# A change to a kernel

A Trainium2 kernel in raw Bass. Each change is traced through the code before it is run; then its result is given, and at the end why.

## The inputs

From the reference program:

~~~python
D_MODEL = 1024
BATCH = 1
SEQ = 256
DEPTH = 1
HG_HEADS = 4
HG_KDIM = 128
HG_VDIM = 128
HG_WIDTH = HG_HEADS * HG_KDIM
CHUNK = 32
LRU_WIDTH = 512
LRU_BLOCKS = 8
LRU_BLOCK_DIM = LRU_WIDTH // LRU_BLOCKS
CONV_WIDTH = 4
LRU_C = 8.0
D_MIX = HG_WIDTH + LRU_WIDTH
D_IN = 4 * HG_WIDTH + 2 * LRU_WIDTH
D_FF = -(-8 * D_MODEL // (3 * 256)) * 256
EPS = 1e-6
D_MIX_2 = D_MODEL
HEAD_DIM = 64
RET_WIDTH = D_MIX_2 // 2
SB_WIDTH = D_MIX_2 - RET_WIDTH
N_RET_HEADS = RET_WIDTH // HEAD_DIM
N_SB_HEADS = SB_WIDTH // HEAD_DIM
RET_CHUNK = 128
SB_BLOCK = 128
ROPE_BASE = 10000.0
IN_COLS = 4 * RET_WIDTH + 3 * SB_WIDTH
N_KEYS = 128
N_EXPERTS = N_KEYS * N_KEYS
PEER_HEADS = 8
PEER_TOPK = 16
PEER_QDIM = 256
PEER_HALF = PEER_QDIM // 2
PEER_BLOCK = 128
_drawn_inputs = setup_inputs
def setup_inputs(seed=0):
    out = dict(first_inputs(seed))
    for name, value in second_inputs(seed + 1).items():
        if name != "x":
            out[name + "_2"] = value
    return out
def setup_inputs(seed=0):
    import zlib
    import numpy as np
    out = dict(_drawn_inputs(seed))
    spreads = {}
    factors = {'hg_norm_w': 3.828,
     'lru_ba': 38.463,
     'lru_bx': 24.39,
     'sb_q_gain_2': 2.954,
     'sb_k_gain_2': 2.955,
     'ffn_norm_w': 3.146}
    for name, (base, spread) in spreads.items():
        noise = np.random.default_rng([zlib.crc32(name.encode()), seed]).standard_normal(out[name].shape)
        drawn = base * np.exp(spread * noise) if base else spread * noise
        out[name] = __import__('jax').numpy.asarray(drawn.astype(out[name].dtype))
    for name, factor in factors.items():
        out[name] = (out[name] * factor).astype(out[name].dtype)
    return out
~~~

## The kernel

This version passes the check below. Parts that the changes do not touch are left out, as marked.

~~~python
import math
from contextlib import ExitStack
import numpy as np
import concourse.bass as bass
from concourse import mybir
ALU = mybir.AluOpType
ACT = mybir.ActivationFunctionType
F32 = mybir.dt.float32
F32R = mybir.dt.float32r
U32 = mybir.dt.uint32
I32 = mybir.dt.int32
AX_X = mybir.AxisListType.X
T = 256
D = 1024
KD = D // 128
FF = 2816
NF = FF // 128
CH = 32
NCH = T // CH
LRU_C = 8.0
EPS = 1e-6
SLOTS = 16
WS = 6
NEXP = 16384
NEG = -3.0e38
VEC = {}
_at = 0
for _name, _n in (("mix", 8), ("ffn", 8), ("fin", 8), ("n1", 8), ("n2", 8), ("conv", 16), ("convb", 4), ("ba", 4),
                  ("bx", 4), ("la", 4), ("lb0", 4), ("lb1", 4), ("hgn", 1), ("retg", 4), ("sbq", 1), ("sbk", 1),
                  ("sbo", 1), ("adab", 48), ("c", 8)):
    VEC[_name] = (_at, _n)
    _at += _n
NVEC = _at
CST = {}
# ... lines 35 to 39 left out
NCST = _at
def shape_constants():
    c = np.zeros((128, NCST), np.float32)
    def put(name, a):
        s, n = CST[name]
        c[:, s:s + n] = np.asarray(a, np.float32).reshape(128, n)
# ... lines 46 to 59 left out
    put("iota", np.tile(np.arange(16), (128, 1)))
# ... lines 61 to 71 left out
    def __init__(self, sem):
        self.sem, self.n, self.items, self.past = sem, 0, [], {}
    def wait(self, *tickets):
        for sem, v in tickets:
            if self.past.get(sem.num, 0) < v:
                self.past[sem.num] = v
                self.items.append(lambda e, sem=sem, v=v: e.wait_ge(sem, v))
    def quiet(self, fn, *tickets):
        self.wait(*tickets)
        self.items.append(fn)
    def do(self, fn, *tickets):
        self.wait(*tickets)
        self.n += 1
        self.items.append(lambda e: fn(e).then_inc(self.sem, 1))
        return self.sem, self.n
    def run(self, eng):
        for f in self.items:
            f(eng)
def build(nc, xT, vecs, cst, decay, pos, w_in, w_out, w_gu, w_down, ada, w_in2, w_out2, w_q, w_iv, w_sv, w_rv, subk, lru_w,
          peer_down, peer_up, out):
    ctx = ExitStack()
    with ctx:
        def sb(name, n, dt=F32):
            return ctx.enter_context(nc.sbuf_tensor(name, [128, n], dt))
        def sem(name):
            return ctx.enter_context(nc.semaphore(name))
        with nc.sbuf_tensor("ring_lo", [128, SLOTS * 1024], F32R) as ring_lo, \
                nc.sbuf_tensor("skip0", [128, 2 * 1024], F32), \
                nc.sbuf_tensor("more_lo", [128, 12 * 1024], F32R) as more_lo, \
                nc.sbuf_tensor("ahi", [128, 4 * T], F32R) as ahi, nc.sbuf_tensor("alo", [128, 4 * T], F32R) as alo:
            pass
        ring_sb = sb("ring_sb", SLOTS * 1024)
        NBLK = 14
# ... lines 105 to 118 left out
        stdt = sb("stdt", 512)
        small = sb("small", 256)
        idsb = sb("idsb", 256, U32)
        tiu = sb("tiu", 32, U32)
        bcu = sb("bcu", 16, U32)
        abu = sb("abu", 32, U32)
        pb = [ctx.enter_context(nc.psum_tensor(f"pb{i}", [128, 512], F32)) for i in range(8)]
        def blk(i, n=1024):
            return arena[:, i * 1024:i * 1024 + n]
        def v3(ap, m):
            return ap.rearrange("p (n m) -> p n m", m=m)
        def half(ap, i):
            return ap[:, i * 512:(i + 1) * 512]
        def one_(ap, h):
            return ap[:, h * T:(h + 1) * T]
        def c_(name):
            s, n = CST[name]
            return cs[:, s:s + n]
        def vc(name, j=0, n=1):
            s = VEC[name][0] + j
            return vv[:, s:s + n]
        P = Queue(sem("s_pe"))
        V = Queue(sem("s_dve"))
        A = Queue(sem("s_act"))
        G = Queue(sem("s_pool"))
        SY = Queue(sem("s_sp"))
# ... lines 145 to 149 left out
        def act(o, i, f, *t, **kw):
            return A.do(lambda e: e.activation(o, i, f, **kw), *t)
        def tt(o, a, b, op, *t):
            return V.do(lambda e: e.tensor_tensor(o, a, b, op), *t)
        def ts(o, a, s1, op0, *t, s2=None, op1=None):
            if op1 is None:
                return V.do(lambda e: e.tensor_scalar(o, a, s1, None, op0), *t)
            return V.do(lambda e: e.tensor_scalar(o, a, s1, s2, op0, op1), *t)
        def stt(o, a, s, b, op0, op1, *t):
            return V.do(lambda e: e.scalar_tensor_tensor(out=o, in0=a, scalar=s, in1=b, op0=op0, op1=op1), *t)
        def vcopy(o, i, *t):
            return V.do(lambda e: e.tensor_copy(o, i), *t)
        def recip(o, i, *t):
            return V.do(lambda e: e.reciprocal(o, i), *t)
        def mm(o, l, r, start, stop, *t, sig=False, skip=False):
            fn = lambda e: e.matmul(o, l, r, start=start, stop=stop, skip_group_check=skip)
            return P.do(fn, *t) if sig else P.quiet(fn, *t)
        def table(name):
            A.quiet(lambda e: e.preload_act_table_set(name))
        MUL, ADD, SUB, MAX, MIN = ALU.mult, ALU.add, ALU.subtract, ALU.max, ALU.min
        LNEXP, SIGM = "natural_log_exp_and_others", "sigmoid_and_others"
        readers = [[] for _ in range(8)]
        turn = [0]
        ringset = [[0, 1, 2, 3]]
        def bank(i=None):
            if i is None:
                i = ringset[0][turn[0] % len(ringset[0])]
                turn[0] += 1
            P.wait(*readers[i])
            readers[i] = []
            return i
        units, freed, place, nth, before = [], {}, [], [], []
        last, cyc = {}, [0]
        def unit(src, where=None):
            if where is None:
                where = cyc[0] % SLOTS
                cyc[0] += 1
            u = len(units)
            units.append(src)
            place.append(where)
            before.append(last.get(where))
            nth.append(1 if before[u] is None else nth[before[u]] + 1)
            last[where] = u
            return u
        def slot(u):
            return ring_sb[:, place[u] * 1024:(place[u] + 1) * 1024]
        def landed(u):
            return s_slot[place[u]], 16 * nth[u]
        groups, ngroup, nsplit = [], [0], [0]
        wsp, wfree = {}, [[] for _ in range(WS)]
        def split_unit(u):
            s = nsplit[0] % WS
            hi, lo = whi[:, s * 1024:(s + 1) * 1024], ring_lo[:, place[u] * 1024:(place[u] + 1) * 1024]
            th = act(hi, slot(u), ACT.Copy, landed(u), *wfree[s])
            q = V if nsplit[0] % 4 == 3 or u in U_wq[4:] else G
            tl = q.do(lambda e: e.tensor_tensor(lo, slot(u), hi.bitcast(F32), SUB), landed(u), th)
            wsp[u] = (s, hi, lo, th, tl)
            nsplit[0] += 1
        def used(u, tk):
            wfree[wsp[u][0]] = [tk]
            freed[u] = [tk]
            held[0] -= 1
        held = [0]
        def ahead(first=None, n=None):
            first = ngroup[0] if first is None else first
            for g in range(first, len(groups) if n is None else first + n):
                new = [u for u in groups[g] if u not in wsp]
                if held[0] + len(new) > WS:
                    break
                for u in new:
                    split_unit(u)
                held[0] += len(new)
        def take(us):
            assert groups[ngroup[0]] == us
            ngroup[0] += 1
            ahead(ngroup[0] - 1)
        class Halves:
            def __init__(self, hi, lo):
                self.hi, self.lo, self.th, self.tl = hi, lo, {}, {}
        X = Halves(lambda k: one_(xhi, k), lambda k: one_(xlo, k))
        def split_x(k, src, t, h=X, slot_k=None, free=()):
            j = k if slot_k is None else slot_k
            h.th[k] = act(h.hi(j), src, ACT.Copy, t, *free)
            h.tl[k] = V.do(lambda e: e.tensor_tensor(h.lo(j), src, h.hi(j).bitcast(F32), SUB), h.th[k], t, *free)
        def products(o, u, c, ks, h, hk, start, stop, sig, skip=False):
            s, hi, lo, th, tl = wsp[u]
            P.wait(th)
            for i, k in enumerate(ks):
                mm(o, hi[:, c(k)], h.hi(hk(k)), start and i == 0, False, h.th[k], skip=skip)
                mm(o, hi[:, c(k)], h.lo(hk(k)), False, False, h.tl[k], skip=skip)
            for i, k in enumerate(ks):
                last = i == len(ks) - 1
                tk = mm(o, lo[:, c(k)], h.hi(hk(k)), False, stop and last, tl, sig=sig and last, skip=skip)
            return tk
        kc = lambda k: slice(k * 128, (k + 1) * 128)
        same = lambda k: k
        steps = []
        def hooks(n=1):
            for _ in range(n):
                if steps:
                    steps.pop(0)()
        def gemm(us, fresh=False, mid=None):
            take(us)
            b = bank()
            if fresh:
                for k in range(KD):
                    for i, u in enumerate(us):
                        tk = products(one_(pb[b], i), u, kc, [k], X, same, k == 0 and i == 0, k == KD - 1, True, skip=True)
                for u in us:
                    used(u, tk)
                return b, tk
            for i, u in enumerate(us):
                tk = products(one_(pb[b], i), u, kc, range(KD), X, same, True, True, True)
                used(u, tk)
                if i == 0:
                    (mid or hooks)()
            return b, tk
        def gemm_tok(us4):
            bs = [bank(), bank()]
            for p in range(2):
                us = us4[2 * p:2 * p + 2]
                take(us)
                if p:
                    hooks()
                for i, u in enumerate(us):
                    s, hi, lo, th, tl = wsp[u]
                    P.wait(th)
                    for kk in range(2):
                        k, cols = 4 * p + 2 * i + kk, slice(kk * 512, (kk + 1) * 512)
                        for tile in range(2):
                            o, tok = pb[bs[tile]][:, :], slice(tile * 128, (tile + 1) * 128)
                            mm(o, X.hi(k)[:, tok], hi[:, cols], k == 0, False, X.th[k])
                            mm(o, X.lo(k)[:, tok], hi[:, cols], False, False, X.tl[k])
                            tk = mm(o, X.hi(k)[:, tok], lo[:, cols], False, k == KD - 1, tl, sig=True)
                    used(u, tk)
            return bs, tk
        for i in range(4):
            SY.quiet(lambda e, i=i: e.dma_start(half(hT, i), half(xT, i)).then_inc(s_x[i], 16))
        A.quiet(lambda e: e.dma_start(cs[:, :], cst).then_inc(s_ld[0], 16))
        A.quiet(lambda e: e.dma_start(vv[:, :], vecs).then_inc(s_ld[3], 16))
        posi = xn[:, 1024:1024 + T].bitcast(I32)
        A.quiet(lambda e: e.dma_start(posi, pos.to_broadcast([128, T])).then_inc(s_ld[2], 16))
        L_cst, L_pos, L_vec = (s_ld[0], 16), (s_ld[2], 16), (s_ld[3], 16)
        def pairs(us):
            for i in range(0, len(us), 2):
                groups.append(us[i:i + 2])
            return us
        U_f = pairs([unit(w_in[4 + i]) for i in range(4)])
        U_qq = pairs([unit(w_in[i]) for i in range(4)])
        U_lx = pairs([unit(w_in[16 + i]) for i in range(4)])
        U_lw = unit(lru_w)
        U_i = pairs([unit(w_iv[i]) for i in range(4)])
        U_lg = pairs([unit(w_in[20 + i]) for i in range(4)])
        U_g = pairs([unit(w_in[12 + i]) for i in range(4)])
        U_wo = pairs([unit(w_out[i]) for i in range(8)])
        U_gate, U_up, U_ada, U_dn, ada_at = [], [], [], [], []
        for j in range(NF + 2):
            if j < NF:
                U_gate.append(unit(w_gu[j]))
                U_up.append(unit(w_gu[NF + j]))
                groups.append([U_gate[j], U_up[j]])
            n = len(U_ada)
            for _ in range(min(48 - n, 3)):
                k, c = len(U_ada) // 6, len(U_ada) % 6
                U_ada.append(unit(ada[k * 128:(k + 1) * 128, c * 1024:(c + 1) * 1024]))
            ada_at.append(range(n, len(U_ada)))
            if j >= 2:
                U_dn.append(unit(w_down[j - 2]))
                if j < NF:
                    groups.append([U_dn[j - 2]])
        groups.append(U_dn[NF - 2:])
        U_sq = pairs([unit(w_in2[16 + i]) for i in range(4)])
        U_sk = pairs([unit(w_in2[20 + i]) for i in range(4)])
        U_sv = pairs([unit(w_sv[i]) for i in range(4)])
        U_rq = pairs([unit(w_in2[i]) for i in range(4)])
        U_rk = pairs([unit(w_in2[4 + i]) for i in range(4)])
        U_rv = pairs([unit(w_rv[i]) for i in range(4)])
        U_dec = [unit(decay[:, 0:1024]), unit(decay[:, 1024:2048])]
        U_rg = pairs([unit(w_in2[12 + i]) for i in range(4)])
        U_wo2 = pairs([unit(w_out2[i]) for i in range(8)])
        U_wq = pairs([unit(w_q[i], (cyc[0] + i % 8) % SLOTS) for i in range(16)])
        hk = lambda k: one_(hT, k)
        xk = lambda k: one_(xn, k)
        class Squares:
            def __init__(self, cols2=None):
                self.cols2, self.late, self.prev = cols2, None, {}
            def feed(self, k, t, free=()):
                s = 0 if k == 0 else 2 + (k - 1) % 6
                o = one_(sq, s)
                ta = act(o, hk(k), ACT.Square, t, *free, *self.prev.get(s, []))
                self.settle()
                self.late = (k, s, o, ta, free)
            def settle(self):
                if self.late is None:
                    return
                k, s, o, ta, free = self.late
                a1, a2 = one_(sq, 0), one_(sq, 1)
                self.late = None
                if k == KD - 1:
                    self.end = [ta]
                    if self.cols2 is not None:
                        self.end.append(ts(one_(sq, s + 1), o, self.cols2(k), MUL, ta, *self.prev[s + 1]))
                    return
                self.t = ta if k == 0 else tt(a1, a1, o, ADD, ta, self.t)
                if self.cols2 is not None:
                    if k == 0:
                        self.t = self.t2 = ts(a2, o, self.cols2(k), MUL, ta, *free)
                    else:
                        self.t2 = stt(a2, o, self.cols2(k), a2, MUL, ADD, ta, self.t2)
                self.prev[s] = [self.t] + ([self.t2] if self.cols2 is not None else [])
            def total(self):
                self.settle()
                self.b = bank()
                n = T if self.cols2 is None else 2 * T
                t = [self.t] if self.cols2 is None else [self.t, self.t2]
                mm(pb[self.b][:, 0:n], c_("ones"), sq[:, 0:n], True, False, *t)
                self.t = mm(pb[self.b][:, 0:n], c_("ones"), sq[:, 2 * T:2 * T + n], False, True, *self.end, sig=True)
            def rstd(self, free=()):
                self.total()
                t = act(stdt[:, 0:T], pb[self.b][:, 0:T], ACT.Ln, self.t, *free, scale=1.0 / D, bias=c_("eps"))
                readers[self.b] = [t]
                return t
        def inv_root(o, i, *t):
            return act(o, i, ACT.Exp, *t, scale=-0.5)
        def normed(squares, scale, shift, dst, t, t_free, h=X, full=False):
            def low(k, th):
                if shift is None:
                    return V.do(lambda e: e.tensor_tensor(h.lo(k), dst(k), h.hi(k).bitcast(F32), SUB), th, *t_free)
                return stt(h.lo(k), dst(k), shift(k), h.hi(k).bitcast(F32), ADD, SUB, th, *t_free)
            for k in range(KD):
                tk = stt(dst(k), hk(k), scale(k), t[0], MUL, MUL, t[1], *t_free)
                if shift is None:
                    h.th[k] = act(h.hi(k), dst(k), ACT.Copy, tk, *t_free)
                else:
# ... lines 384 to 398 left out
        t_pos = vcopy(cosT[:, :], posi, L_pos)
        normed(s0, lambda k: vc("mix", k), None, xk, (one_(rstd, 0), t_r0), (t_pos,))
        fin2 = small[:, 128:136]
        t_fin2 = tt(fin2, vc("fin", 0, 8), vc("fin", 0, 8), MUL)
        lbm, e0, e1, lbd, oml = (small[:, 4 * i:4 * i + 4] for i in range(5))
        sp, su, sp_acc, nsp = (small[:, 20 + 8 * i:24 + 8 * i] for i in range(4))
        cs8 = small[:, 52:60]
        w2_ = small[:, 60:64]
        t = tt(lbm, vc("lb0", 0, 4), vc("lb1", 0, 4), MAX)
        ta = tt(e0, vc("lb0", 0, 4), lbm, SUB, t)
        tb = tt(e1, vc("lb1", 0, 4), lbm, SUB, t)
        t_ = ts(sp, vc("la", 0, 4), -1.0, MUL)
        t_ = tt(su, vc("la", 0, 4), sp, MAX, t_)
        ta = act(e0, e0, ACT.Exp, ta)
        tb = act(e1, e1, ACT.Exp, tb)
# ... lines 414 to 418 left out
        def softplus_table():
# ... lines 420 to 428 left out
            t = ts(sp, sp, 0.0, MAX, t)
            t = stt(sp, sp_acc, 2.0, sp, MUL, ADD, t)
            return ts(nsp, sp, -LRU_C, MUL, t)
        def rope_tables():
            ang, kk_, rr_ = cosT[:, :], one_(stdt, 0), one_(stdt, 1)
            MAGIC = 12582912.0
            t = ts(ang, ang, c_("invf"), MUL, t_pos, t_r0)
            t = ts(kk_, ang, 1.0 / (2 * math.pi), MUL, t, s2=MAGIC, op1=ADD)
            t = ts(kk_, kk_, -MAGIC, ADD, t)
            c1 = 6.28125
            c2 = float(np.float32(round((2 * math.pi - c1) * 2 ** 21) / 2 ** 21))
            c3 = 2 * math.pi - c1 - c2
            for cc in (c1, c2, c3):
                t = stt(ang, kk_, -cc, ang, MUL, ADD, t)
            PI_ = 3.1415925
            t = ts(ang, ang, PI_, MIN, t, s2=-PI_, op1=MAX)
            t1 = act(sinT[:, :], ang, ACT.Sin, t)
            t2 = act(rr_, ang, ACT.Sin, t, scale=0.5)
            t = tt(rr_, rr_, rr_, MUL, t2)
            return [t1, ts(cosT[:, :], rr_, -2.0, MUL, t, t1, s2=1.0, op1=ADD)]
        sf, ff, kk, lf, bb, eb, kdec, qs, qdec, vtok, kstT, scT = (blk(i) for i in range(12))
        Sst = arena[:, 12 * 1024:14 * 1024]
        lx, xc, lg, gs = xn[:, 0:1024], xn[:, 1024:2048], bb, qs
        t_X = [*X.th.values(), *X.tl.values()]
        table(SIGM)
        t_z = V.do(lambda e: e.memset(scT, 0.0))
# ... lines 455 to 465 left out
        for i in range(2):
# ... lines 467 to 471 left out
            if i == 0:
                t_cs = act(cs8, vc("c", 0, 8), ACT.Sigmoid)
                t_c = tt(cs8, cs8, vc("c", 0, 8), MUL, t_cs)
        table(LNEXP)
        t_lf = act(lf, ff, ACT.Ln, *t_f)
# ... lines 477 to 488 left out
        for i in range(2):
# ... lines 490 to 492 left out
            for j in (2 * i, 2 * i + 1):
                tj = ts(one_(xc, j), one_(lx, j), vc("conv", 12 + j), MUL, t, *t_X, s2=vc("convb", j), op1=ADD)
                for tap in (2, 1, 0):
                    s = 3 - tap
                    tj = stt(xc[:, j * T + s:(j + 1) * T], lx[:, j * T:(j + 1) * T - s], vc("conv", tap * 4 + j),
                             xc[:, j * T + s:(j + 1) * T], MUL, ADD, tj)
                t_xc.append(tj)
# ... lines 500 to 511 left out
        for tile in range(2):
            b = bank(6 + tile)
            for h in range(4):
                s = slice(h * T + tile * 128, h * T + tile * 128 + 128)
                tk = mm(pb[b][:, h * 128:(h + 1) * 128], kdec[:, s], qdec[:, s], True, True, t_kd, t_qd, sig=True)
            t = V.do(lambda e, o=v3(half(scT, tile), 128), i=v3(pb[b][:, :], 128): e.copy_predicated(o, hgm, i), tk, t_z)
            readers[b] = [t]
# ... lines 519 to 525 left out
        for hp in range(2):
            b = bank(6 + hp)
            for hh in range(2):
                h = 2 * hp + hh
                for tile in range(2):
                    mm(pb[b][:, hh * T + tile * 128:hh * T + tile * 128 + 128],
                       vtok[:, tile * 512 + h * 128:tile * 512 + h * 128 + 128],
                       scT[:, tile * 512 + h * 128:tile * 512 + h * 128 + 128], hh == 0 and tile == 0, False,
                       t_sc[tile], t_v[tile], skip=True)
        t_S, t_in = [None] * NCH, [None] * NCH
        NS = 4
        def Sof(c):
            return Sst[:, (c % NS) * 512:(c % NS + 1) * 512]
        def state_step(c):
            b = bank(4 + c % 2)
            tile, r = c // 4, 32 * (c % 4)
            for h in range(4):
                tk = mm(pb[b][:, h * 128:(h + 1) * 128], kstT[r:r + 32, tile * 512 + h * 128:tile * 512 + h * 128 + 128],
                        vtok[r:r + 32, tile * 512 + h * 128:tile * 512 + h * 128 + 128], True, True,
                        t_kT[tile], t_v[tile], sig=h == 3)
            fr = [t_in[c + 1 - NS]] if c + 1 - NS >= 1 else []
            if c == 0:
                t = vcopy(Sof(1), pb[b][:, :], tk)
            else:
                for h in range(4):
                    hs = slice(h * 128, (h + 1) * 128)
                    t = stt(Sof(c + 1)[:, hs], Sof(c)[:, hs], eb[:, h * T + c * CH + CH - 1:h * T + c * CH + CH],
                            pb[b][:, hs], MUL, ADD, tk, t_S[c], t_eb, *fr)
            readers[b] = [t]
            t_S[c + 1] = t
        def inter_step(c):
            if c == 0:
                return
            for h in range(4):
                tk = mm(pb[6 + h // 2][:, (h % 2) * T + c * CH:(h % 2) * T + (c + 1) * CH],
                        Sof(c)[:, h * 128:(h + 1) * 128], qdec[:, h * T + c * CH:h * T + (c + 1) * CH],
                        False, c == NCH - 1, t_S[c], sig=h == 3, skip=True)
            t_in[c] = tk
        def lru_gates():
            t_r, t_ig = [], []
            for gi, (dst, bias, lst) in enumerate(((ff, "ba", t_r), (lf, "bx", t_ig))):
                for i in range(2):
                    b = bank()
                    for jj in range(2):
                        j = 2 * i + jj
                        tk = mm(one_(pb[b], jj), slot(U_lw)[:, (gi * 4 + j) * 128:(gi * 4 + j + 1) * 128],
                                one_(xc, j), True, True, landed(U_lw), t_xc[j], sig=True)
                    for jj in range(2):
                        j = 2 * i + jj
                        t = act(one_(dst, j), one_(pb[b], jj), ACT.Sigmoid, tk, t_k, t_lf, t_b, bias=vc(bias, j))
                        lst.append(t)
                    readers[b] = [t]
# ... lines 578 to 588 left out
        for i in range(2):
# ... lines 590 to 596 left out
            t = act(g_, g_, ACT.Tanh, t, scale=math.sqrt(2.0 / math.pi))
            t = stt(g_, g_, 1.0, x_, ADD, MUL, t)
            t_lg.append(ts(g_, g_, 0.5, MUL, t))
            inter_step(2 * i + 1)
# ... lines 601 to 603 left out
        t = tt(la_, a_, a_, MUL, t_a, t_th)
        t = stt(la_, la_, 1.0, th_, ADD, MUL, t)
        t = act(la_, la_, ACT.Sqrt, t)
        t_bi = tt(la_, la_, ig_, MUL, t, t_i)
# ... lines 608 to 622 left out
        M = Halves(X.hi, X.lo)
# ... lines 624 to 629 left out
        def hg_norm():
            for hp in range(2):
                b = bank(4 + hp)
                tk = mm(pb[b][:, :], c_("ones"), half(sq, hp), True, True, tq[hp], sig=True)
                t = act(half(stdt, 0), pb[b][:, :], ACT.Ln, tk, *tm[-1:], scale=1.0 / 128, bias=c_("eps"))
                readers[b] = [t]
                t = inv_root(half(rstd, 0), half(stdt, 0), t, *tm[-1:])
                t = stt(half(eb, hp), pb[6 + hp][:, :], vc("hgn"), half(rstd, 0), MUL, MUL, t, t_in[NCH - 1], tq[hp], *t_S[1:])
                readers[6 + hp] = [t]
                tm.append(t)
                t = tt(half(eb, hp), half(eb, hp), half(gs, hp), MUL, t, t_gs[hp])
                for k in (2 * hp, 2 * hp + 1):
                    split_x(k, one_(eb, k), t, M, free=(t_win,))
        def residual(us, h, first, squares, between, gate=None, free=()):
            rest = [k for k in range(KD) if k not in first]
            us = [us[2 * i:2 * i + 2] for i in range(4)]
            bs = []
            for i in range(3):
                take(us[i])
                bs.append(bank())
                for j, u in enumerate(us[i]):
                    products(one_(pb[bs[i]], j), u, kc, first, h, same, j == 0, False, False, skip=True)
                if i == 0:
                    between()
            for i in range(4):
                if i == 3:
                    take(us[3])
                    bs.append(bank())
                    for j, u in enumerate(us[3]):
                        products(one_(pb[bs[3]], j), u, kc, first, h, same, j == 0, False, False, skip=True)
                for j, u in enumerate(us[i]):
                    tk = products(one_(pb[bs[i]], j), u, kc, rest, h, same, False, True, True, skip=True)
                    used(u, tk)
                for j in range(2):
                    k = 2 * i + j
                    if gate is None:
                        tv = tt(hk(k), hk(k), one_(pb[bs[i]], j), ADD, tk)
                    else:
                        tv = stt(hk(k), one_(pb[bs[i]], j), gate(k), hk(k), MUL, ADD, tk)
                    squares.feed(k, tv, free)
                readers[bs[i]] = [tv]
                if i < 2:
                    ahead()
            return tk
        X.th, X.tl = {}, {}
        s1 = Squares()
        tp = residual(U_wo, M, [4, 5, 6, 7], s1, hg_norm, free=tm)
        t = s1.rstd()
        t = inv_root(one_(rstd, 0), one_(stdt, 0), t)
        normed(s1, lambda k: vc("ffn", k), None, xk, (one_(rstd, 0), t), (tp, t_y), h=X)
        accm, acch, accl = arena[:, 2 * 1024:8 * 1024], more_lo[:, 6 * 1024:], more_lo[:, 0:6 * 1024]
        sgm = [arena[:, i * T:(i + 1) * T] for i in range(4)]
        atk = Halves(lambda j: one_(ahi, j), lambda j: one_(alo, j))
        table(SIGM)
        t_rope = rope_tables()
        table(SIGM)
        ringset[0] = [0, 1, 2]
        for b in range(4, 8):
            bank(b)
        t_dn = [None] * NF
        def ada_part(n):
            k, c = n // 6, n % 6
            o, u = accm[:, c * 1024:(c + 1) * 1024], U_ada[n]
            if k == 0:
                t = ts(o, slot(u), cs8[:, 0:1], MUL, landed(u), t_c, *tm)
            else:
                t = stt(o, slot(u), cs8[:, k:k + 1], o, MUL, ADD, landed(u), t_ac[c])
            freed[u] = [t]
            t_ac[c] = t
            if k == KD - 1:
                ada_late.append(c)
        def ada_split():
            if ada_late:
                c = ada_late.pop(0)
                o, hi, lo = (a[:, c * 1024:(c + 1) * 1024] for a in (accm, acch, accl))
                t = act(hi, o, ACT.Copy, t_ac[c])
                t_ac[c] = V.do(lambda e: e.tensor_tensor(lo, o, hi.bitcast(F32), SUB), t)
        ada_late = []
        t_ac = {}
        s2 = Squares(lambda k: fin2[:, k:k + 1])
        for j in range(NF + 2):
            if j < NF:
                b, tk = gemm([U_gate[j], U_up[j]], j == 0)
                s = sgm[j % 4]
                fr = [atk.th[j - 4], atk.tl[j - 4]] if j >= 4 else []
                t = act(s, one_(pb[b], 0), ACT.Sigmoid, tk, *fr, *t_ac.values() if j < 4 else ())
                t = tt(s, one_(pb[b], 0), s, MUL, t)
                t = tt(s, s, one_(pb[b], 1), MUL, t)
                readers[b] = [t]
                split_x(j, s, t, atk, slot_k=j % 4, free=[t_dn[j - 4]] if j >= 4 else [])
            ada_split()
            for n in ada_at[j]:
                ada_part(n)
            if 2 <= j < NF:
                k = j - 2
                take([U_dn[k]])
                for n in range(8):
                    tk = products(one_(pb[4 + n // 2], n % 2), U_dn[k], lambda _, n=n: kc(n), [k], atk, lambda k: k % 4,
                                  k == 0 and n % 2 == 0, False, n == 7, skip=True)
                used(U_dn[k], tk)
                t_dn[k] = tk
        t_ffn = t
        mod = small[:, 64:112]
        def ada_sums(c0, c1):
            b = bank()
            for n in range(c0, c1):
                for part in (acch, accl):
                    tk = mm(pb[b][:, 2 * n:2 * n + 2], part[:, n * 128:(n + 1) * 128], one_r[:, :], part is acch, part is accl,
                            *t_ac.values(), sig=n == c1 - 1 and part is accl)
            def take_sums():
                both = pb[b][:, 0:96].rearrange("p (n c) -> p n c", c=2)[:, :, 0]
                readers[b] = [tt(mod[:, c0:c1], both[:, c0:c1], vc("adab", c0, c1 - c0), ADD, tk)]
                return readers[b][0]
            return take_sums
        ringset[0] = [0, 1, 2, 3]
        t_mod = ada_sums(0, 24)()
        g1s, g2s = small[:, 112:120], small[:, 120:128]
        t1 = stt(g1s, mod[:, 8:16], 1.0, vc("n1", 0, 8), ADD, MUL, t_mod)
        t1 = tt(g1s, g1s, vc("fin", 0, 8), MUL, t1)
        t_mods = [t1, t_mod]
        table(LNEXP)
        take(U_dn[NF - 2:])
        for i in range(4):
            for n in (2 * i, 2 * i + 1):
                for k in (NF - 2, NF - 1):
                    tk = products(one_(pb[4 + i], n % 2), U_dn[k], lambda _, n=n: kc(n), [k], atk, lambda k: k % 4,
                                  False, k == NF - 1, True, skip=True)
            for n in (2 * i, 2 * i + 1):
                tv = tt(hk(n), hk(n), one_(pb[4 + i], n % 2), ADD, tk)
                s2.feed(n, tv, (t_fin2,))
            readers[4 + i] = [tv]
        for u in U_dn[NF - 2:]:
            used(u, tk)
        ringset[0] = [0, 1, 2, 3]
        t_gu = tk
        sub = [subk_sb[:, 0:1024], subk_sb[:, 1024:2048]]
        for i in range(2):
            A.quiet(lambda e, i=i: e.dma_start(sub[i], subk[:, i * 1024:(i + 1) * 1024]).then_inc(s_ld[4], 16), tk)
        L_sub = s_ld[4], 32
        r1, r2 = one_(rstd, 0), one_(rstd, 1)
        s2.total()
        s12 = pb[s2.b]
        t1 = vcopy(one_(stdt, 0), s12[:, 0:T], s2.t)
        t = stt(one_(stdt, 1), one_(stdt, 0), EPS, s12[:, T:2 * T], MUL, ADD, t1)
        readers[s2.b] = [t]
        t = act(one_(stdt, 1), one_(stdt, 1), ACT.Ln, t, scale=1.0 / D, bias=c_("eps2"))
        t_rr = inv_root(r2, one_(stdt, 1), t)
        t1 = act(one_(stdt, 0), one_(stdt, 0), ACT.Ln, t1, t, scale=1.0 / D, bias=c_("eps"))
        t_r1 = inv_root(r1, one_(stdt, 0), t1)
        late_sums = ada_sums(24, 48)
        normed(s2, lambda k: g1s[:, k:k + 1], lambda k: mod[:, k:k + 1], xk, (r2, t_rr), (*t_mods, t_gu, s2.t))
        t_X = [*X.th.values(), *X.tl.values()]
        t_x1 = [stt(hk(k), hk(k), vc("fin", k), r1, MUL, MUL, t_r1, *t_X) for k in range(KD)]
        t_mod2 = late_sums()
        t_g2s = stt(g2s, mod[:, 32:40], 1.0, vc("n2", 0, 8), ADD, MUL, t_mod2)
        rq2, rk2, sbq, sbk, rv, sv, rgs = (blk(i) for i in range(7))
        scR = [arena[:, 7 * 1024 + i * 384:7 * 1024 + (i + 1) * 384] for i in range(4)]
        w9 = 9 * 1024 - 512
        az, be, st = ([arena[:, w9 + (3 * a + i) * 384:w9 + (3 * a + i + 1) * 384] for i in range(3)] for a in range(3))
        raw, tmp, yr, ys = sq[:, 0:1024], sq[:, 1024:2048], xn[:, 0:1024], xn[:, 1024:2048]
        cb = cosT[:, :].unsqueeze(1).broadcast_to([128, 2, T])
        sb_ = sinT[:, :].unsqueeze(1).broadcast_to([128, 2, T])
        t_tmp = {0: s2.t, 1: s2.t}
        t_raw = {0: s2.t, 1: s2.t}
        def rope(us, dst):
            done = []
            def turn(i, t):
                b2 = bank()
                tk = mm(pb[b2][:, :], c_("rot"), half(raw, i), True, True, t, sig=True)
                ta = tt(v3(half(dst, i), T), v3(half(raw, i), T), cb, MUL, t, *t_rope, *t_ac.values())
                t = tt(v3(half(raw, i), T), v3(pb[b2][:, :], T), sb_, MUL, tk, ta)
                readers[b2] = [t]
                t_raw[i] = tt(half(dst, i), half(dst, i), half(raw, i), ADD, t)
                done.append(t_raw[i])
            for i in range(2):
                b, tk = gemm(us[2 * i:2 * i + 2])
                t = act(half(raw, i), pb[b][:, :], ACT.Copy, tk, t_raw[i])
                readers[b] = [t]
                hooks()
                steps.insert(0, lambda i=i, t=t: turn(i, t))
            return done
        def group_rms(src, gain, i, dst, *t):
            tq = act(half(tmp, i), src, ACT.Square, t_tmp[i], *t)
            b = bank()
            tk = mm(pb[b][:, :], c_("bd64"), half(tmp, i), True, True, tq, sig=True)
            ta = act(half(tmp, i), pb[b][:, :], ACT.Ln, tk, bias=c_("eps"))
            readers[b] = [ta]
            tr = inv_root(half(tmp, i), half(tmp, i), ta)
            t_tmp[i] = stt(dst, src, gain, half(tmp, i), MUL, MUL, tr)
            return t_tmp[i]
        def head_scores(kT, qT, h, t):
            r, j = 64 * (h % 2), h // 2
            b = bank()
            mm(pb[b][:, 0:T], kT[r:r + 64, j * T:j * T + 128], qT[r:r + 64, j * T:(j + 1) * T], True, True, *t)
            tk = mm(pb[b][:, T:T + 128], kT[r:r + 64, j * T + 128:(j + 1) * T], qT[r:r + 64, j * T + 128:(j + 1) * T],
                    True, True, sig=True)
            return b, tk
        def head_out(w, v, h, b, t):
            r, o = 64 * (h % 2), (h // 2 % 2) * T
            mm(pb[b][r:r + 64, o:o + T], v[:, h * 64:(h + 1) * 64], w[:, 0:T], True, False, *t, skip=True)
            return mm(pb[b][r:r + 64, o + 128:o + T], v[:, 512 + h * 64:512 + (h + 1) * 64], w[:, T:T + 128],
                      False, True, sig=True, skip=True)
        def normed_heads(us, dst, gain):
            done = []
            for i in range(2):
                b, tk = gemm(us[2 * i:2 * i + 2], us is U_sq and i == 0)
                t = act(half(dst, i), pb[b][:, :], ACT.Copy, tk, *t_ac.values())
                readers[b] = [t]
                steps.append(lambda i=i, t=t: done.append(group_rms(half(dst, i), gain, i, half(dst, i), t)))
            return done
        def token_major(us, dst):
            done = []
            bs, tk = gemm_tok(us)
            for tile in range(2):
                t = act(half(dst, tile), pb[bs[tile]][:, :], ACT.Copy, tk, *t_ac.values())
                readers[bs[tile]] = [t]
                done.append(t)
            return done
        t_sq = normed_heads(U_sq, sbq, vc("sbq"))
        t_sk = normed_heads(U_sk, sbk, vc("sbk"))
        t_sv = token_major(U_sv, sv)
        sbm = c_("sbm").unsqueeze(1).broadcast_to([128, 2, 128])
        def diag(ap):
            return bass.AP(ap.tensor, ap.offset, [ap.ap[0], [256, 2], [1, 128]])
        t_be, t_st, t_w, t_ys, t_cum = {}, {}, {}, {}, {}
        def sb_logits(h):
            n = h % 3
            b, tk = head_scores(sbk, sbq, h, [*t_sq, *t_sk])
            t_abs = act(az[n], pb[b][:, 0:384], ACT.Abs, tk, *([t_ys[h - 3]] if h >= 3 else [s2.t]), scale=0.125)
            t = act(az[n], az[n], ACT.Exp, t_abs, scale=-1.0)
            t = act(az[n], az[n], ACT.Ln, t, bias=c_("one"))
            tb = ts(be[n], pb[b][:, 0:384], 0.125, MUL, t_abs, *([t_w[h - 3]] if h >= 3 else []), s2=0.0, op1=MIN)
            tb = tt(be[n], be[n], az[n], SUB, tb, t)
            t = stt(st[n], pb[b][:, 0:384], -0.125, be[n], MUL, ADD, tb, *([t_cum[h - 3]] if h >= 3 else []))
            readers[b] = [t]
            t_be[h] = tb
            t_st[h] = tt(diag(st[n]), diag(st[n]), sbm, MUL, t)
        def sb_weights(h):
            n = h % 3
            b = bank()
            mm(pb[b][:, 0:384], c_("tri"), st[n], True, False, t_st[h], skip=True)
            tk = mm(pb[b][:, 128:256], c_("ones"), st[n][:, 256:384], False, True, sig=True, skip=True)
            t_cum[h] = tk
            t = tt(be[n], be[n], pb[b][:, 0:384], ADD, tk, t_be[h])
            readers[b] = [t]
            t = act(az[n], be[n], ACT.Exp, t)
            t_w[h] = tt(diag(az[n]), diag(az[n]), sbm, MUL, t)
        def sb_out(h):
            if h % 4 == 0:
                bank(6 + h // 4)
            t_ys[h] = head_out(az[h % 3], sv, h, 6 + h // 4, [t_w[h], *t_sv])
        def sb_step(i):
            if i < 8:
                sb_logits(i)
            if 1 <= i <= 8:
                sb_weights(i - 1)
            if 2 <= i:
                sb_out(i - 2)
        M = Halves(X.hi, X.lo)
        t_sbn = {}
        def sb_norm(i):
            t = act(half(ys, i), pb[6 + i][:, :], ACT.Copy, t_ys[4 * i + 3], *t_X)
            readers[6 + i] = [t]
            t_sbn[i] = group_rms(half(ys, i), vc("sbo"), i, half(ys, i), t)
        steps += [lambda i=i: sb_step(i) for i in range(10)]
        steps += [lambda i=i: sb_norm(i) for i in range(2)]
# ... lines 896 to 903 left out
        def ret_scores(h):
            b, tk = head_scores(rk2, rq2, h, [*t_rq, *t_rk])
            dec = slot(U_dec[h // 4])[:, (h % 4) * T:(h % 4 + 1) * T]
            w = scR[h % 4]
            fr = [t_yr[h - 4]] if h >= 4 else []
            tt(w[:, 0:T], pb[b][:, 0:T], dec, MUL, tk, landed(U_dec[h // 4]), *fr)
            t = tt(w[:, T:T + 128], pb[b][:, T:T + 128], dec[:, 0:128], MUL)
            readers[b] = [t]
            t_scR[h] = t
            freed[U_dec[h // 4]] = [t]
        def ret_out(h):
            if h % 4 == 0:
                bank(4 + h // 4)
            t_yr[h] = head_out(scR[h % 4], rv, h, 4 + h // 4, [t_scR[h], *t_rv])
        t_rg = []
        t_yc = {}
        def ret_mean(i):
            t = act(half(yr, i), pb[4 + i][:, :], ACT.Copy, t_yr[4 * i + 3], *t_X)
            readers[4 + i] = [t]
            b = bank()
            tk = mm(pb[b][:, :], c_("bd64"), half(yr, i), True, True, t, sig=True)
            t = tt(half(yr, i), half(yr, i), pb[b][:, :], SUB, tk)
            readers[b] = [t]
            t_yc[i] = t
        def ret_norm(i):
            tq = act(half(tmp, i), half(yr, i), ACT.Square, t_yc[i], t_tmp[i])
            b = bank()
            tk = mm(pb[b][:, :], c_("bd64"), half(tmp, i), True, True, tq, sig=True)
            ta = act(half(tmp, i), pb[b][:, :], ACT.Ln, tk, bias=c_("eps"))
            readers[b] = [ta]
            t_tmp[i] = inv_root(half(tmp, i), half(tmp, i), ta)
# ... lines 935 to 938 left out
        b, tk = gemm(U_rg[0:2])
        t_rg0 = act(half(rgs, 0), pb[b][:, :], ACT.Copy, tk, *t_ac.values())
        readers[b] = [t_rg0]
        for h in range(4, 8):
# ... lines 943 to 949 left out
        def ret_norms():
            for i in range(2):
                ret_norm(i)
                for k in (2 * i, 2 * i + 1):
                    t_yc[i] = stt(one_(yr, k), one_(yr, k), vc("retg", k), one_(tmp, k), MUL, MUL, t_tmp[i])
            table(SIGM)
            t = act(half(raw, 0), half(rgs, 0), ACT.Sigmoid, t_rg0, t_raw[0])
            t_rg.append(tt(half(rgs, 0), half(rgs, 0), half(raw, 0), MUL, t))
# ... lines 958 to 962 left out
        t = act(half(raw, 1), pb[b][:, :], ACT.Sigmoid, tk, t_raw[1])
        t = tt(half(rgs, 1), pb[b][:, :], half(raw, 1), MUL, t, *t_ac.values())
        readers[b] = [t]
        t_rg.append(t)
        table(LNEXP)
        def gated():
            late = None
            for k in range(4):
                t = tt(one_(yr, k), one_(yr, k), one_(rgs, k), MUL, t_yc[k // 2], t_rg[k // 2])
                M.th[k] = act(M.hi(k), one_(yr, k), ACT.Copy, t, t_win2)
                if late is not None:
                    low(late, t)
                late = k
            low(late, t)
        def low(k, t):
            M.tl[k] = V.do(lambda e: e.tensor_tensor(M.lo(k), one_(yr, k), M.hi(k).bitcast(F32), SUB), M.th[k], t, t_win2)
        s3 = Squares()
        tp = residual(U_wo2, M, [4, 5, 6, 7], s3, gated, gate=lambda k: mod[:, 16 + k:17 + k],
                      free=(*t_x1, *t_tmp.values(), *t_rg))
        t = s3.rstd()
        t = inv_root(one_(rstd, 0), one_(stdt, 0), t)
        X = Halves(X.hi, X.lo)
        t_h2 = normed(s3, lambda k: g2s[:, k:k + 1], lambda k: mod[:, 24 + k:25 + k], xk, (one_(rstd, 0), t),
                      (tp, *M.tl.values(), *M.th.values(), t_g2s), h=X, full=True)
        t_X = [*t_h2]
        SC = [blk(0, 2048), blk(2, 2048)]
# ... lines 989 to 1002 left out
        def query(h, mid):
            b, tk = gemm(U_wq[2 * h:2 * h + 2], h == 0, mid)
            t = act(qry[h % 2], pb[b][:, :], ACT.Copy, tk, s3.t, *([t_sco[h - 2]] if h >= 2 else []))
            readers[b] = [t]
            t_qry[h] = t
        t_qry = {}
        def scores(h):
            b = bank()
            for tile in range(2):
                for p in range(2):
                    c = (2 * h + p) % 8
                    tk = mm(pb[b][:, (2 * tile + p) * 128:(2 * tile + p + 1) * 128],
                            qry[h % 2][:, p * T + tile * 128:p * T + tile * 128 + 128], sub[h // 4][:, c * 128:(c + 1) * 128],
                            True, True, t_qry[h], L_sub, sig=True)
            t_sco[h] = tk
            for tile in range(2):
# ... lines 1019 to 1021 left out
        def turned(src, dst, tile, t0, free=()):
            lst = []
            for g in range(2):
                b = bank()
                for n in range(4):
                    fn = lambda e, o=pb[b][:, n * 128:(n + 1) * 128], \
                        i=src(4 * g + n)[:, tile * 128:(tile + 1) * 128]: e.transpose(o, i, c_("ident"))
                    tk = P.do(fn, *t0)
                t = act(dst[:, g * 512:(g + 1) * 512], pb[b][:, :], ACT.Copy, tk, *free)
                readers[b] = [t]
                lst.append(t)
            return lst
        def gate_rows():
            lst = []
            for g in range(2):
                b = bank()
                for n in range(4):
                    k = 4 * g + n
                    t = ts(dg[:, k * 128:(k + 1) * 128], c_("ident"), mod[:, 40 + k:41 + k], MUL, s3.t)
                    tk = mm(pb[b][:, n * 128:(n + 1) * 128], c_("ones"), dg[:, k * 128:(k + 1) * 128], True, True, t,
                            sig=True)
                t = act(g2b[:, g * 512:(g + 1) * 512], pb[b][:, :], ACT.Copy, tk, t_sco[7])
                readers[b] = [t]
                lst.append(t)
            return lst
        def top16(src, tmp_, vals, idx, *t):
            t1 = V.do(lambda e: e.max(vals[:, 0:8], src), *t)
            V.do(lambda e: e.max_index(idx[:, 0:8], vals[:, 0:8], src), t1)
            t1 = V.do(lambda e: e.match_replace(tmp_, vals[:, 0:8], src, NEG), t1)
            t1 = V.do(lambda e: e.max(vals[:, 8:16], tmp_), t1)
            return V.do(lambda e: e.max_index(idx[:, 8:16], vals[:, 8:16], tmp_), t1)
        t_ids, t_gt = {}, {}
        def choose(n):
# ... lines 1055 to 1073 left out
            t = V.do(lambda e: e.tensor_reduce(iab, v3(eq, 16), AX_X, ADD), t)
            t_ids[n] = stt(idsb[:, n * 16:(n + 1) * 16], iab[:, 0:16], 128.0, iab[:, 16:32], MUL, ADD, t)
            tr = recip(ssum, ssum, te)
            t = ts(gts[:, n * 16:(n + 1) * 16], exn, ssum, MUL, tr)
# ... lines 1078 to 1081 left out
        fifo = [(p, freed[last[p]]) for p in others] + [(SLOTS + i, t_X) for i in range(3)]
        row_uses = [0] * len(rows_at)
        def gather(table_, col, tk_ids):
            s, free = fifo.pop(0)
            o = rows_at[s]
            row_uses[s] += 1
            G.quiet(lambda e: e.indirect_dma_start(
                o, None, table_, bass.IndirectOffsetOnAxis(ap=idsb[:, col:col + 1], axis=0)).then_inc(s_row[s], 16),
                tk_ids, *free)
            return s, o, (s_row[s], 16 * row_uses[s])
        R = 4
        NB = 256 // R
        BPC = 16 // R
        downs = {}
        t_mmu = {}
        def down_rows(i):
            downs[i] = [gather(peer_down, i * R + j, t_ids[i // BPC]) for j in range(R)]
        def down_dots(i):
            tile = i // (NB // 2)
            for j in range(R):
                s, o, tl = downs[i][j]
                col = i * R + j
                t = V.do(lambda e, o=o, col=col, tile=tile: e.tensor_tensor_reduce(
                    o, o, h2t[tile], 1.0, 0.0, MUL, ADD, aa[:, col:col + 1]), tl, *t_h2t[tile])
                fifo.append((s, [t]))
            return act(ae[:, i * R:i * R + R], aa[:, i * R:i * R + R], ACT.Gelu, t)
        def weights_of(i, te):
            cols = slice(i * R, i * R + R)
            t = tt(ae[:, cols], ae[:, cols], gts[:, cols], MUL, te, t_gt[i // BPC][1])
            return [act(dgr[col % 16], c_("ident"), ACT.Copy, t, *([t_mmu[col - 16]] if col >= 16 else []),
                        scale=ae[:, col:col + 1]) for col in range(i * R, i * R + R)]
        ups = {}
        def prepare(i):
            if i + 1 < NB and i + 1 not in downs:
                down_rows(i + 1)
            te = down_dots(i)
            if i % BPC == 1 and i // BPC + 2 < 16:
                choose(i // BPC + 2)
            t_dg = weights_of(i, te)
            ups[i] = [(*gather(peer_up, i * R + j, t_ids[i // BPC]), t_dg[j]) for j in range(R)]
        def add_rows(i):
            tile = i // (NB // 2)
            for j in range(R):
# ... lines 1125 to 1130 left out
                mm(pb[4 + 2 * tile][:, :], dgr[col % 16], o[:, 0:512], first, end, tl, t_d)
                tk = mm(pb[5 + 2 * tile][:, :], dgr[col % 16], o[:, 512:1024], first, end, sig=True)
                t_mmu[col] = tk
                fifo.append((s, [tk]))
            return tk
        def finish(tile, tk):
            for g in range(2):
                gsl = slice(g * 512, (g + 1) * 512)
                t = tt(dg[:, 0:512], pb[4 + 2 * tile + g][:, :], g2b[:, gsl], MUL, tk, *t_g2, (V.sem, V.n))
                t = tt(x2t[:, gsl], x2t[:, gsl], dg[:, 0:512], ADD, t, *t_x2t)
            A.quiet(lambda e: e.dma_start(out[tile * 128:(tile + 1) * 128, :], x2t).then_inc(s_out, 16), t)
# ... lines 1142 to 1167 left out
        for u, src in enumerate(units):
            SY.quiet(lambda e, u=u, src=src: e.dma_start(slot(u), src).then_inc(s_slot[place[u]], 16),
                     *(freed[before[u]] if before[u] is not None else []))
        SY.wait((s_out, 32))
        block = ctx.enter_context(nc.Block())
        @block.sync
        def _(e):
            SY.run(e)
        @block.gpsimd
        def _(e):
            G.run(e)
        @block.scalar
        def _(e):
            A.run(e)
        @block.vector
        def _(e):
            V.run(e)
        @block.tensor
        def _(e):
            P.run(e)
def kernel(**inputs):
# ... lines 1189 to 1193 left out
    def fm(v):
        return v.reshape(-1, 128).T
    def units(w):
        n = w.shape[1] // 128
        return _np.ascontiguousarray(w.reshape(8, 128, n, 128).transpose(2, 1, 0, 3)).reshape(n, 128, 1024)
    def rows(w):
        return _np.ascontiguousarray(w.reshape(4, 2, 128, 512).transpose(0, 2, 1, 3)).reshape(4, 128, 1024)
    def twice(v):
        return _np.concatenate([v.reshape(-1), v.reshape(-1)]).reshape(128, 1)
# ... lines 1203 to 1228 left out
    for name, v in arrays.items():
        v = _np.ascontiguousarray(v)
        feed[f"in_{name}"] = v
        args.append(nc.dram_tensor(f"in_{name}", v.shape, _mybir.dt.from_np(v.dtype), kind="ExternalInput").ap())
    o = nc.dram_tensor("out_0", (256, 1024), _mybir.dt.float32, kind="ExternalOutput").ap()
# ... lines 1234 to 1237 left out
~~~

## The check

Each version is built for the chip and then run in the instruction-level simulator with its race detector on. The run must end, and the outputs must be finite and agree with the reference within bounds. A version can fail by a data race, a semaphore race, a deadlock, NaN or inf, wrong values, a read of memory that it has not written, or a refusal by the build. The simulator fills memory that was never written with NaN and refuses most reads of bytes that still belong to an earlier tile.

## Change 1, to the kernel above

~~~diff
--- before.py
+++ after.py
@@ -302,6 +302,8 @@
         U_lg = pairs([unit(w_in[20 + i]) for i in range(4)])
         U_g = pairs([unit(w_in[12 + i]) for i in range(4)])
         U_wo = pairs([unit(w_out[i]) for i in range(8)])
+        def ada_kc(n):
+            return n % 24 // 3, n // 24 * 3 + n % 3
         U_gate, U_up, U_ada, U_dn, ada_at = [], [], [], [], []
         for j in range(NF + 2):
             if j < NF:
@@ -309,8 +311,8 @@
                 U_up.append(unit(w_gu[NF + j]))
                 groups.append([U_gate[j], U_up[j]])
             n = len(U_ada)
-            for _ in range(min(48 - n, 3)):
-                k, c = len(U_ada) // 6, len(U_ada) % 6
+            for _ in range(min(48 - n, 2 + (j < 2))):
+                k, c = ada_kc(len(U_ada))
                 U_ada.append(unit(ada[k * 128:(k + 1) * 128, c * 1024:(c + 1) * 1024]))
             ada_at.append(range(n, len(U_ada)))
             if j >= 2:
@@ -688,7 +690,7 @@
             bank(b)
         t_dn = [None] * NF
         def ada_part(n):
-            k, c = n // 6, n % 6
+            k, c = ada_kc(n)
             o, u = accm[:, c * 1024:(c + 1) * 1024], U_ada[n]
             if k == 0:
                 t = ts(o, slot(u), cs8[:, 0:1], MUL, landed(u), t_c, *tm)
@@ -735,7 +737,7 @@
             for n in range(c0, c1):
                 for part in (acch, accl):
                     tk = mm(pb[b][:, 2 * n:2 * n + 2], part[:, n * 128:(n + 1) * 128], one_r[:, :], part is acch, part is accl,
-                            *t_ac.values(), sig=n == c1 - 1 and part is accl)
+                            *(t_ac[n // 8] for n in range(c0, c1)), sig=n == c1 - 1 and part is accl)
             def take_sums():
                 both = pb[b][:, 0:96].rearrange("p (n c) -> p n c", c=2)[:, :, 0]
                 readers[b] = [tt(mod[:, c0:c1], both[:, c0:c1], vc("adab", c0, c1 - c0), ADD, tk)]
~~~

### Trace

1. Hunks.
- Hunk 1 adds `ada_kc(n)`: k = n%24//3, c = n//24*3 + n%3.
- Hunk 2 sets the ada units per trip to `2 + (j < 2)`, indexed by `ada_kc`. It touches `U_ada`, `ada_at`, ring places, `s_slot` and `freed`.
- Hunk 3 makes `ada_part` use `ada_kc`: `accm`, `acch`, `accl`, `t_ac`, `ada_late`.
- Hunk 4 makes the matmuls of `ada_sums` wait only on `t_ac` of their own columns.

2. Are all 48 units made? Trips j=0,1 give 3 each (n=0..5). Trips j=2..22 give 2 each, n = 2j+2 and 2j+3, so j=22 ends at n=47. At j=23, `min(48 - n, 2)` is 0. The map gives n=0 → (0,0), n=23 → (7,2), n=24 → (0,3), n=47 → (7,5). Each (k,c) appears once with k rising per column, and loader and `ada_part` share the function, so the sums in `accm` are right.

3. When is each column split? `ada_split()` runs before the parts of a trip and pops one column.
- k=7 of columns 0,1,2 is n=21 (j=9), then n=22,23 (j=10). Splits fall at j=10, 11, 12.
- k=7 of columns 3,4,5 is n=45 (j=21), then n=46,47 (j=22).
- j=22 splits column 3 and appends 4 and 5. j=23 splits column 4. The loop `range(NF + 2)` ends there, with `ada_late == [5]`.
No printed line after the loop calls `ada_split`, and the code from the loop to `late_sums` is printed without gaps. Before the change, k=7 came at j=14,15 and the six splits ran at j=15..20. Now column 5 is never split.

4. First reader. `ada_sums(0, 24)` reads `part[:, n*128:(n+1)*128]` for n<24, columns 0..2, and waits on `t_ac[0..2]`. Those are the VectorE subtract tickets, each behind its `act(hi, ...)` ticket, so this group is ordered.

5. Second reader. `ada_sums(24, 48)` reaches n=40..47, `acch[:, 5120:6144]` and `accl[:, 5120:6144]`. It waits on `t_ac[5]`, the last `stt` into `accm`, which writes neither. What do those bytes hold?
- `accl = more_lo[:, 0:6*1024]`, `acch = more_lo[:, 6*1024:]`. Column 5 is therefore block 5 and block 11 of `more_lo`.
- `more_lo` starts after `ring_lo` (16 blocks) and `skip0` (2). The scope closes and `ring_sb` (16 blocks) takes over from the start, so `more_lo` lies over later allocations.
- The allocation of `arena` is in lines 105 to 118, left out. The printed slices `accm = arena[2..8)` with `accl` on `more_lo` 0..6 are consistent with `more_lo` starting at arena block 2. On that layout `accl` column 5 overlays `accm` column 5, and `acch` column 5 overlays arena block 13.
- Under the name `more_lo`, the only printed writers are the two instructions in `ada_split`. Neither runs for c=5.
The matmul for n=40 reads bytes never written under that name; any content came through another tensor. The simulator refuses most reads of bytes that belong to an earlier tile, and bytes that nobody wrote fall in the same class. The run stops there. If the read were let through, `mod[:, 40:48]` would take the unsplit sum plus stale data, and `gate_rows` would spread that to the output.

6. Does the FFN wait `*t_ac.values() if j < 4` still hold? At j=1 it names columns 0..2 from j=0, which carry `*tm` through `ts(..., t_c, *tm)`. It is intact because trip 0 still makes three k=0 parts.

7. First write of columns 3..5 at j=11,12: `ts(o, slot(u), cs8[:, 0:1], MUL, landed(u), t_c, *tm)` carries the same waits. The `acch` writes for column 0 at j=10 wait on `t_ac[0]`, a chain that starts at `*tm`. No new unordered pair comes from this.

8. Can the ring deadlock? A trip now takes 5 units for j=2..21 (gate, up, two ada, down), against up to 6 before. The unit sixteen places back is about three trips older. Its `freed` ticket comes from `used` or from `ada_part` of that older trip. `ahead` holds at most WS=6 split units, roughly two trips of gate, up and down, about 10 ring places. Units at j=22 (n=46,47) are freed in trip 22, while the `U_sq` splits that reuse places are queued from `take` in later code or by `ahead` at j=21. At that `take([U_dn[19]])` the held set is dn19, dn20, dn21, sq0, sq1 = 5. The run of units from gate j=21 to sq1 is 5+3+1+2 = 11 places, so sq1 reuses a place from trip 19 or 20, already consumed. No cycle forms.

9. Build: every `freed[u]` is set, because all 48 parts run. `t_ac[5]` exists, so hunk 4 raises no key error. Total units and SBUF space are unchanged, and no operand is new.

10. Weighing. Steps 4, 6, 7 and 8 close. Step 3 leaves column 5 unsplit on every schedule, and step 5 follows it to the matmul of `late_sums` at n=40 reading `acch[:, 5120:5248]`. The expected first failure is a refused read of unwritten or foreign bytes. Wrong values through `mod[:, 40:48]` rank second, since the overlay rests on left-out allocations.

Verdict before the run: it reads memory that it has not written, or goes out of bounds (chance of passing: 3 in 100).

### Result

The version read memory that it had not written, or went out of bounds.

~~~text
RuntimeError: Attempt to read data for sbuf tensor more_lo (id: 8) accessed memory that's potentially conflicting with
  - arena (line 95, 
~~~

## Trying a fix

Steps 3 and 5 found this: `more_lo` in the message is `acch`/`accl`, and the conflicting `arena` is likely column 5 of `accm`, left unsplit in `ada_late`. The message is cut after line 95. A repair must empty `ada_late` before `late_sums`; draining it keeps the new load order.

~~~diff
--- before.py
+++ after.py
@@ -745,4 +745,6 @@
             return take_sums
         ringset[0] = [0, 1, 2, 3]
+        while ada_late:
+            ada_split()
         t_mod = ada_sums(0, 24)()
         g1s, g2s = small[:, 112:120], small[:, 120:128]
~~~

The drain splits column 5 once, after its last `stt`, and stores the subtract ticket in `t_ac[5]`, on which the matmuls of columns 24 to 47 then wait. No unit, ring place or space total changes. The activation waits on a VectorE ticket already queued, so no cycle appears. Later writes over these bytes follow PE tickets issued after `late_sums`. What remains is a second fault in left-out lines or behind the narrower waits of `ada_sums`. Chance of passing: 90 in 100.

The patched version passed the check.

The run confirms that the drain ends the refused read and that no second fault stops the check; the patched version was not run on a chip. The patch cures the fault and keeps all four hunks. It gives up a little order freedom: the split of column 5 now stands ahead of the `tt` of `take_sums` in VectorE's queue. No run tested the narrower waits of `ada_sums` alone. The try's guess that the conflicting bytes were column 5 of `accm` does not fit the printed order. `for part in (acch, accl)` makes the first unsplit read that of `acch`, and on the layout of step 5 that lies over arena block 13, a part of `Sst`; only the later read of `accl` would meet column 5 of `accm`. The layout itself rests on left-out allocations.

## Why change 1 failed

The rule is the simulator's, as the check states it: most reads of bytes that still belong to an earlier tile are refused. The missing write comes from the code. Before the change the six splits ended at j=20, inside the loop. The message names no instruction. A chip would be harmed too: it would sum leftover `arena` bytes into `mod[:, 40:48]`, which `gate_rows` reads (not run).

The trace in hindsight. Step 3 decided it by counting splits against trips, and step 5 followed that to the read in `ada_sums(24, 48)`; both hold.

Step 5 rested on left-out allocations for the overlay. The message settles that `more_lo` overlaps `arena` and that the read is refused. It does not settle the guessed start at arena block 2, nor whether `acch` or `accl` was refused, though the code reads `acch` first. Step 5 also says that the last `stt` into `accm` "writes neither"; that is true by name only, since on its own layout the `stt` writes the bytes of column 5 of `accl`, with the unsplit sum.

The wrong values ranked second in step 10 come from the same missing split, and the patched version does not have them. The failing run stopped early; the patched version leaves the unit order alone and ran to its end, which supports step 8 in the simulator.

To carry over. When a change moves work to later trips of a loop that drains deferred steps one per trip, count the entries added against the trips left and check that the list is empty before its results are read. A wait on a ticket such as `t_ac[c]` does not show this, since the ticket may still be that of the earlier stage.
